# A change to a kernel

A Trainium2 kernel in Tile. Each change is traced through the code before it is run; then its result is given, and at the end why.

## The inputs

From the reference program:

~~~python
D_MODEL = 1024
BATCH = 1
SEQ = 512
DEPTH = 1
CONV_CH = D_MODEL // 2
CONV_WIDTH = 31
N_HEADS = 8
HEAD_DIM = 64
ATTN_WIDTH = N_HEADS * HEAD_DIM
D_FF = ((8 * D_MODEL // 3 + 255) // 256) * 256
Q_BLOCK = 128
EPS = 1e-6
COL_SIZES = (2 * CONV_CH,
             ATTN_WIDTH,
             ATTN_WIDTH,
             ATTN_WIDTH,
             N_HEADS,
             D_MODEL,
             D_MODEL)
IN_COLS = sum(COL_SIZES)
COL_SPLITS = tuple(int(s) for s in np.cumsum(COL_SIZES)[:-1])
kernel_name = "hybrid_conformer_conv_fox_attention_swiglu"
_drawn_inputs = setup_inputs
def setup_inputs(seed: int = 0) -> dict:
    key = jax.random.key(seed)
    ks = jax.random.split(key, 20)
    f32 = jnp.float32
    def nrm(k, shape, fan_in):
        return jax.random.normal(k, shape, f32) * fan_in ** -0.5
    def gain(k, shape):
        return 1.0 + 0.02 * jax.random.normal(k, shape, f32)
    return {
        "x": jax.random.normal(ks[0], (BATCH, SEQ, D_MODEL), f32),
        "g_mix": gain(ks[1], (DEPTH, D_MODEL)),
        "w_in": nrm(ks[2], (DEPTH, D_MODEL, IN_COLS), D_MODEL),
        "b_forget": jax.random.uniform(ks[3], (DEPTH, N_HEADS), f32, 2.0, 5.0),
        "w_dw": nrm(ks[4], (DEPTH, CONV_WIDTH, CONV_CH), CONV_WIDTH),
        "b_dw": 0.02 * jax.random.normal(ks[5], (DEPTH, CONV_CH), f32),
        "g_conv_ln": gain(ks[6], (DEPTH, CONV_CH)),
        "b_conv_ln": 0.02 * jax.random.normal(ks[7], (DEPTH, CONV_CH), f32),
        "w_conv_out": nrm(ks[8], (DEPTH, CONV_CH, D_MODEL), CONV_CH),
        "g_q": gain(ks[9], (DEPTH, HEAD_DIM)),
        "g_k": gain(ks[10], (DEPTH, HEAD_DIM)),
        "w_attn_out": nrm(ks[11], (DEPTH, ATTN_WIDTH, D_MODEL), ATTN_WIDTH),
        "w_out": nrm(ks[12], (DEPTH, D_MODEL, D_MODEL), D_MODEL),
        "g_ffn": gain(ks[13], (DEPTH, D_MODEL)),
        "w_ffn_in": nrm(ks[14], (DEPTH, D_MODEL, 2 * D_FF), D_MODEL),
        "w_ffn_out": nrm(ks[15], (DEPTH, D_FF, D_MODEL), D_FF),
    }
def setup_inputs(seed=0):
    import zlib
    import numpy as np
    out = dict(_drawn_inputs(seed))
    spreads = {}
    factors = {'g_mix': 5.522,
     'b_dw': 10.492,
     'g_conv_ln': 20.209,
     'b_conv_ln': 48.698,
     'g_q': 8.0,
     'g_k': 8.0,
     'g_ffn': 10.351}
    for name, (base, spread) in spreads.items():
        noise = np.random.default_rng([zlib.crc32(name.encode()), seed]).standard_normal(out[name].shape)
        drawn = base * np.exp(spread * noise) if base else spread * noise
        out[name] = __import__('jax').numpy.asarray(drawn.astype(out[name].dtype))
    for name, factor in factors.items():
        out[name] = (out[name] * factor).astype(out[name].dtype)
    return out
~~~

## The kernel

This version passes the check below. Parts that the changes do not touch are left out, as marked.

~~~python
from contextlib import ExitStack, contextmanager
import concourse.bass as bass
import concourse.tile as tile
from concourse import mybir
from concourse._compat import with_exitstack
from concourse.masks import make_causal_mask, make_identity, make_upper_triangular
F32 = mybir.dt.float32
F32R = mybir.dt.float32r
BF16 = mybir.dt.bfloat16
AF = mybir.ActivationFunctionType
ALU = mybir.AluOpType
AX = mybir.AxisListType
P = 128
S = 512
NT = S // P
D = 1024
KT = D // P
CC = 512
NJ = CC // P
CW = 31
H = 8
HD = 64
AW = H * HD
DFF = 2816
NF = DFF // P
EPS = 1e-6
NEG = -1e30
A1, A2, Q0, K0, V0, GA0, GB0 = 0, 512, 1024, 1536, 2048, 2568, 3592
@with_exitstack
def hybrid_layer(ctx, tc, x, g_mix, w_in, b_forget, w_dw, b_dw, g_ln, b_ln, w_conv_out,
                 g_q, g_k, w_attn_out, w_out, g_ffn, w_ffn_in, w_ffn_out, out):
    nc = tc.nc
    A, G = nc.scalar, nc.gpsimd
    x, out = x[0], out[0]
    w_in, w_conv_out, w_attn_out = w_in[0], w_conv_out[0], w_attn_out[0]
    w_out, w_ffn_in, w_ffn_out = w_out[0], w_ffn_in[0], w_ffn_out[0]
    keep = ctx.enter_context(tc.tile_pool(name="keep", bufs=1))
    wp = ctx.enter_context(tc.tile_pool(name="wp", bufs=2))
    big = ctx.enter_context(tc.tile_pool(name="big", bufs=1))
    sm = ctx.enter_context(tc.tile_pool(name="sm", bufs=4))
    ps = ctx.enter_context(tc.tile_pool(name="ps", bufs=4, space=bass.MemoryType.PSUM))
    side = tc.alloc_tile_pool(name="side", bufs=1, side="right", reuse_waits="tile")
    ctx.enter_context(tc.manual_schedule())
    def acc(n=512):
        return ps.tile([P, n], F32, tag="acc", name="acc")
    def mx(n=512):
        return ps.tile([P, n], F32, tag="mx", name="mx")
    def slot(dt=F32, name="s2"):
        return big.tile([P, 542], dt, tag="s2", bufs=26, name=name)
    def g8(dt=F32, name="g8"):
        return side.tile([P, 4, 512], dt, tag="g8", bufs=5, name=name)
    def x4(dt=F32, name="x4"):
        return big.tile([P, D], dt, tag="x4", bufs=4, name=name)
    def wk(dt=F32, name="wk"):
        return big.tile([P, 512], dt, tag="wk", bufs=4, name=name)
    def split(hi, lo, src):
        A.copy(hi, src)
        V.tensor_tensor(lo, src, hi.bitcast(F32), op=ALU.subtract)
    class Line:
        now = 0
        threads = []
# ... lines 62 to 65 left out
        def pe_adds(cls, ns):
            cls.pe += ns
            while cls.filler and cls.ve <= cls.pe - cls.margin:
                ve = cls.ve
                if next(cls.filler, True):
                    cls.filler = None
                cls.ve += min(ve - cls.pe, 0)
        @classmethod
        def ve_adds(cls, ns):
            cls.ve = max(cls.ve, cls.pe) + ns
        @classmethod
        def spawn(cls, gen, delay=0, order=0):
            th = [cls.now + delay, gen, order]
            cls.threads.append(th)
            return th
        @classmethod
        def step(cls, th):
            try:
                th[0] = cls.now + next(th[1])
            except StopIteration:
                cls.threads.remove(th)
        @classmethod
        def tick(cls):
            cls.now += 1
            for th in sorted(cls.threads, key=lambda th: th[2]):
                while th in cls.threads and th[0] <= cls.now:
                    cls.step(th)
        @classmethod
        def join(cls, *ths):
            for th in ths:
                while th in cls.threads:
                    cls.pe = max(cls.pe, cls.ve)
                    cls.step(th)
    class Clocked:
        def __init__(self, engine, adds):
            self.engine, self.adds = engine, adds
        def __getattr__(self, name):
            f = getattr(self.engine, name)
            def call(out, *args, **kw):
                n = 1
                for d in out.shape[1:]:
                    n *= d
                self.adds(name, n, args)
                return f(out, *args, **kw)
            return call
    def v_adds(name, n, args):
        if name in ("tensor_reduce", "bn_stats"):
            n = 512
        Line.ve_adds((66 + n * (8 if name == "reciprocal" else 1)) / 0.96 + 20)
    def t_adds(name, n, args):
        if name == "transpose":
            Line.pe_adds(56 if args[0].dtype == F32R else 107)
        else:
            Line.pe_adds(max(n / 2.4, 107) if args[0].dtype == F32R else n / 0.6)
    V, T = Clocked(nc.vector, v_adds), Clocked(nc.tensor, t_adds)
    plan = []
    def add_group(w, kt, nk, c0, n, pair=None):
        first = len(plan)
        for k0 in range(0, kt, nk):
            plan.append(dict(w=w, k0=k0, nk=nk, c0=c0, n=n, pair=pair))
        return range(first, len(plan))
    ga1 = [add_group(w_in, KT, 4, A1 + j * P, P, A2 + j * P) for j in range(2)]
    ga2 = add_group(w_in, KT, 2, A1 + 256, 256, A2 + 256)
    gq = add_group(w_in, KT, 2, Q0, 512)
# ... lines 130 to 132 left out
    gg = [add_group(w_in, KT, 2, (GA0, GB0)[wh] + g * 512, 512) for wh, g in order_g]
    gya = [add_group(w_attn_out, 4, 2, g * 512, 512) for g in range(2)]
    gyc = [add_group(w_conv_out, 4, 2, g * 512, 512) for g in range(2)]
    go = [add_group(w_out, KT, 2, c * 512, 512) for c in range(2)]
    RAW = 3
    by_dma = [*range(gq[0], gg[0][0]), *range(gg[1][0], gg[-1][-1] + 1)]
    loaded, ready = [], []
    def halves(d):
        return [(0, d["c0"])] + ([(d["n"], d["pair"])] if d["pair"] is not None else [])
    def w_rows(d, c0):
        rows = d["w"][d["k0"] * P:(d["k0"] + d["nk"]) * P, :].rearrange("(k p) c -> p k c", p=P)
        return rows[:, :, c0:c0 + d["n"]]
    def load(i):
        while len(loaded) <= min(i, len(plan) - 1):
            d = plan[len(loaded)]
            n = d["n"]
            cols = n * (1 if d["pair"] is None else 2)
            raw = wp.tile([P, d["nk"], cols], F32, tag="raw", bufs=RAW, name="wraw")
            for at, c0 in halves(d):
                nc.sync.dma_start(raw[:, :, at:at + n], w_rows(d, c0))
            loaded.append(raw)
    def prepare(i):
        while len(ready) <= min(i, len(plan) - 1):
# ... lines 156 to 158 left out
            hi = wp.tile(list(raw.shape), F32R, tag="whi", bufs=3, name="whi")
            lo = wp.tile(list(raw.shape), F32R, tag="wlo", bufs=3, name="wlo")
# ... lines 161 to 169 left out
    def chunk(i):
        prepare(i + 2)
        load(i + 2 + RAW)
        d = plan[i]
        return ready[i][0], ready[i][1], d["k0"], d["nk"]
    def mm3(o, l_hi, l_lo, r_hi, r_lo, first, last):
        T.matmul(o, l_hi, r_hi, start=first, stop=False)
        T.matmul(o, l_hi, r_lo, start=False, stop=False)
        T.matmul(o, l_lo, r_hi, start=False, stop=last)
    def t_block(o, ch, col, r_of, k_end, passes=(0, 1, 2), by_k=True):
        hi, lo, k0, nk = ch
        if by_k and passes == (0, 1, 2):
            order = [(kk, p) for kk in range(nk) for p in passes]
        else:
            order = [(kk, p) for p in passes for kk in range(nk)]
        for kk, p in order:
            T.matmul(o, (hi, hi, lo)[p][:, kk, col:col + P], r_of(k0 + kk)[p == 1],
                     start=k0 + kk == 0 and p == 0, stop=k0 + kk == k_end and p == 2)
    def t_group(group, cols, r_of, done, before=None):
        bank = [acc() for _ in cols]
        k_end = plan[group[-1]]["k0"] + plan[group[-1]]["nk"] - 1
        for i in group:
            ch = chunk(i)
            if before:
                before(i)
            for s, col in enumerate(cols):
                t_block(bank[s], ch, col, r_of, k_end)
                if i == group[-1]:
                    done(s, bank)
                Line.tick()
    def n_group(group, l_of, done, tail=1, accs=acc):
        n = plan[group[0]]["n"]
        bank = [accs(n) for _ in range(NT)]
        k_end = plan[group[-1]]["k0"] + plan[group[-1]]["nk"] - 1
        def one(ch, t):
            hi, lo, k0, nk = ch
            for kk in range(nk):
                l_hi, l_lo = l_of(k0 + kk, t)
                mm3(bank[t], l_hi, l_lo, hi[:, kk, :], lo[:, kk, :], k0 + kk == 0, k0 + kk == k_end)
        body, last = group[:len(group) - tail], group[len(group) - tail:]
        for i in body:
            ch = chunk(i)
            for t in range(NT):
                one(ch, t)
                Line.tick()
        prepare(last[0] + 2)
        load(last[0] + 2 + RAW)
        chs = [ready[i] + (plan[i]["k0"], plan[i]["nk"]) for i in last]
        todo = [(t, ch) for t in range(NT) for ch in chs]
        for t, ch in todo:
            one(ch, t)
            if t == NT - 1 and (tail == 1 or ch is not chs[-1]):
                prepare(last[0] + 3 + [c is ch for c in chs].index(True))
            if ch is chs[-1]:
                done(t, bank[t])
            Line.tick()
    def gain_row(g, queue):
        rows = [slot(name="grow")[0:1, :512] for _ in range(2)]
        for c, r_ in enumerate(rows):
            queue.dma_start(r_, g[:, c * 512:(c + 1) * 512])
        return rows
    def gain_bcast(row, bank):
        res = []
        for c in range(2):
            b_ = bank()
            T.matmul(b_, onesr.bitcast(F32)[0:1, :], row[c], start=True, stop=True)
            res.append(b_)
        return res
    row = gain_row(g_mix, nc.sync)
    onesr = keep.tile([P, P], F32R, name="onesr")
    V.memset(onesr.bitcast(F32), 1.0)
    ident = keep.tile([P, P], F32, name="ident")
    make_identity(nc, ident)
    nhalf = keep.tile([P, 32], F32, name="nhalf")
    V.memset(nhalf, -0.5)
    xt = [x4(name=f"x{t}") for t in range(NT)]
    def load_x(t):
        for c in (0, 512):
            nc.sync.dma_start(xt[t][:, c:c + 512], x[t * P:(t + 1) * P, c:c + 512])
# ... lines 249 to 255 left out
    hT_hi = side.tile([P, KT, S], F32R, name="hT_hi")
    hT_lo = side.tile([P, KT, S], F32R, name="hT_lo")
    def rstd(ss, scale, n=1):
        ms = sm.tile([P, n], F32, tag=f"ms{n}", bufs=4 if n == 1 else 2, name="ms")
        V.tensor_scalar(ms, ss, scale, EPS, op0=ALU.mult, op1=ALU.add)
        return power(ms, n)
    def power(ms, n=1):
        r = sm.tile([P, n], F32, tag=f"rs{n}", bufs=4 if n == 1 else 2, name="rs")
        G.tensor_tensor(r, ms, nhalf[:, :n], op=ALU.pow)
        return r
    def half(tl, c):
        return tl[:, c * 512:c * 512 + 512]
    def mean_sq(dst, tl, c):
        junk = wk(BF16, name="junk")
        A.activation(junk, half(tl, c), AF.Square, scale=D ** -0.5, accum_out=dst[:, c:c + 1])
    def rstd2(ms2):
        ms = sm.tile([P, 1], F32, tag="ms1", name="ms")
        V.scalar_tensor_tensor(ms, ms2[:, 0:1], EPS, ms2[:, 1:2], op0=ALU.add, op1=ALU.add)
        return power(ms)
    def x_stats(t):
        ms2 = sm.tile([P, 2], F32, tag="ms2", name="ms2")
        for c in range(2):
            mean_sq(ms2, xt[t], c)
        return rstd2(ms2)
    def transpose4(src):
        pt = mx()
        for k in range(4):
            T.transpose(pt[:, k * P:(k + 1) * P], src[:, k * P:(k + 1) * P], ident)
        return pt
    def to_hT(t, c, pt, hi, lo):
        split(hi[:, c * 4:c * 4 + 4, t * P:(t + 1) * P], lo[:, c * 4:c * 4 + 4, t * P:(t + 1) * P],
              pt.rearrange("p (k c) -> p k c", c=P))
    def x_scale(t, c, inv):
        V.scalar_tensor_tensor(half(xt[t], c), half(xt[t], c), inv, g_ps[c], op0=ALU.mult, op1=ALU.mult)
    def x_rest(t):
        for c in range(2):
            x_scale(t, c, inv[t])
        yield 3
        for c in range(2):
            to_hT(t, c, transpose4(half(xt[t], c)), hT_hi, hT_lo)
    apad = [None] * NJ
    def conv_in(j, p1, p2, c0=0, n=S):
        sg = wk(name="sg")
        A.activation(sg[:, :n], p2, AF.Sigmoid)
        V.tensor_tensor(apad[j][:, 30 + c0:30 + c0 + n], p1, sg[:, :n], op=ALU.mult)
    for j in range(NJ):
        apad[j] = slot(name=f"apad{j}")
        G.memset(apad[j][:, :30], 0.0)
    def first_pairs(groups, r_hi, r_lo, late, done, early=None):
        (a0, a1), (b0, b1) = groups
        def ahead(i):
            prepare(i)
            load(i + RAW)
        ahead(a0)
        banks = {}
# ... lines 311 to 336 left out
    inv = [x_stats(0), None, None, None]
    x_scale(0, 0, inv[0])
    pt0 = [transpose4(half(xt[0], 0))]
    inv[1] = x_stats(1)
# ... lines 341 to 349 left out
    def x_second():
        pt = transpose4(half(xt[1], 1))
        prepare(1)
        ms2 = sm.tile([P, 2], F32, tag="ms2", name="ms2")
        mean_sq(ms2, xt[2], 0)
        to_hT(1, 1, pt, hT_hi, hT_lo)
        mean_sq(ms2, xt[2], 1)
        inv[2] = rstd2(ms2)
        inv[3] = x_stats(3)
# ... lines 359 to 361 left out
    identr = side.tile([P, P], F32R, name="identr")
    A.copy(identr, ident)
    prm_n = big.tile([34, CC], F32, tag="wk", bufs=4, name="prm_n")
# ... lines 365 to 368 left out
    gqk = side.tile([P, 2, HD], F32, name="gqk")
    G.dma_start(gqk[:, 0, :], g_q.broadcast_to([P, HD]))
    G.dma_start(gqk[:, 1, :], g_k.broadcast_to([P, HD]))
    bf = side.tile([P, H], F32, name="bf")
    G.dma_start(bf, b_forget.broadcast_to([P, H]))
    tri = big.tile([P, P], F32, tag="wk", bufs=4, name="tri")
    make_upper_triangular(nc, tri, 1.0, diag=True)
    mask = side.tile([P, S], F32, name="mask")
    G.memset(mask, 0.0)
    make_causal_mask(nc, mask[:, 384:512], NEG)
    trir = side.tile([P, P], F32R, name="trir")
    prm = side.tile([P, NJ, 34], F32, name="prm")
# ... lines 381 to 390 left out
    def conv():
        for js in ((0, 1), (2, 3)):
            for tap in range(CW):
                for j in js:
                    yield False
                    if tap == 0:
                        V.tensor_scalar(cv[j][:, :S], apad[j][:, 0:S], prm[:, j, 0:1], prm[:, j, CW:CW + 1],
                                        op0=ALU.mult, op1=ALU.add)
                    else:
                        V.scalar_tensor_tensor(cv[j][:, :S], apad[j][:, tap:tap + S], prm[:, j, tap:tap + 1],
                                               cv[j][:, :S], op0=ALU.mult, op1=ALU.add)
    Line.filler = conv()
    def conv_done(s, bank):
        if s % 2:
            conv_in(2 + s // 2, bank[s - 1], bank[s])
    t_group(ga2, [0, 256, 128, 384], h_r, conv_done)
    def qk_done(dst):
        def done(t, b):
            A.copy(dst[:, t, :], b)
        return done
    def qk_norm(dst, gain):
        ssh = sm.tile([P, NT * H], F32, tag="ssh", bufs=2, name="ssh")
# ... lines 413 to 417 left out
        inv = rstd(ssh, 1.0 / HD, NT * H)
# ... lines 419 to 433 left out
    fz = side.tile([P, NT, H], F32, name="fz")
    def v_done(g):
        def done(t, b):
            raw = wk(name="v")
            n = 256 + H * g
            A.copy(raw[:, :n], b[:, :n])
            if g == 1:
                V.tensor_tensor(fz[:, t, :], raw[:, 256:256 + H], bf, op=ALU.add)
            src = raw[:, :256].rearrange("p (q b d) -> p q b d", b=2, d=HD)
            for odd in range(2):
                A.copy(v4(t, g)[:, :, odd, odd, :], src[:, :, odd, :])
            for odd in range(2):
                G.tensor_tensor(v4(t, g)[:, :, odd, 1 - odd, :], src[:, :, odd, :],
                                v4(t, g)[:, :, odd, odd, :].bitcast(F32), op=ALU.subtract)
        return done
    c_q = side.tile([P, NT, H, 2], F32R, name="c_q")
    c_k = side.tile([P, NT, H, 2], F32R, name="c_k")
# ... lines 451 to 453 left out
        az, e, t1, t2, sr, lf, pre, c_n = (part(scr, i) for i in range(8))
        V.tensor_scalar(az, fz, -1.0, None, op0=ALU.mult)
        V.tensor_tensor(az, az, fz, op=ALU.max)
        A.activation(e, az, AF.Exp, scale=-1.0)
        yield 2
        V.tensor_scalar(az, fz, 0.0, None, op0=ALU.min)
        V.tensor_scalar(t1, e, 2.0, None, op0=ALU.add)
        V.reciprocal(t1, t1)
        V.tensor_tensor(t1, t1, e, op=ALU.mult)
        V.tensor_tensor(t2, t1, t1, op=ALU.mult)
# ... lines 464 to 466 left out
        V.scalar_tensor_tensor(sr, sr, 1.0, t1, op0=ALU.add, op1=ALU.mult)
# ... lines 468 to 477 left out
        T.matmul(co, trir, fl2(lf_hi), start=True, stop=False)
        T.matmul(co, trir, fl2(lf_lo), start=False, stop=False)
        T.matmul(co, onesr, fl2(pr_hi), start=False, stop=False)
        T.matmul(co, onesr, fl2(pr_lo), start=False, stop=True)
# ... lines 482 to 488 left out
    for i in range(2):
        a_ = side.tile([P, NT, 196], F32R, name=f"sq{i}")
        b_ = side.tile([P, NT, 132], F32R, name=f"sk{i}")
# ... lines 492 to 495 left out
    OT = [None] * 4
    def h_split(h):
        hs = slice(h * HD, (h + 1) * HD)
        sq, sk = sq_t[h % 2], sk_t[h % 2]
        A.copy(sk[:, :, 64:128], kn[:, :, hs])
        A.copy(sq[:, :, 0:64], qn[:, :, hs])
        A.copy(sq[:, :, 64:128], sq[:, :, 0:64].bitcast(F32))
        G.tensor_tensor(sk[:, :, 0:64], kn[:, :, hs], sk[:, :, 64:128].bitcast(F32), op=ALU.subtract)
        G.tensor_tensor(sq[:, :, 128:192], qn[:, :, hs], sq[:, :, 0:64].bitcast(F32), op=ALU.subtract)
    def h_aug(h):
        G.tensor_copy(sq_t[h % 2][:, :, 192:194], c_q[:, :, h, :].bitcast(F32))
        G.tensor_copy(sk_t[h % 2][:, :, 130:132], c_k[:, :, h, :].bitcast(F32))
    def h_tr(src, c0, n, copy):
        pt = mx()
        for t in range(NT):
            T.transpose(pt[:n, t * P:(t + 1) * P].bitcast(F32R), src[:, t, c0:c0 + n], identr)
        o = slot(F32R, "qkt")
        copy(o[:n, :S], pt[:n, :])
        return o
    where = {0: (0, 0), 1: (1, 0), 2: (2, 0), 3: (2, 256)}
    def h_scores(ops):
        k1, q1, k2, q2 = ops
        banks = {3: mx(), 2: mx(), 1: mx()}
        banks[0] = banks[2]
# ... lines 520 to 530 left out
        for i in (3, 2, 1, 0):
            n = (i + 1) * P
            pr = wk(name="p")
            nm = sm.tile([P, 1], F32, tag="nm", name="nm")
            V.tensor_tensor_reduce(pr[:, :n], sp[i], mask[:, 512 - n:], -1.0, 3.0e38,
                                   op0=ALU.add, op1=ALU.min, accum_out=nm)
            rsum = sm.tile([P, 1], F32, tag="rsum", name="rsum")
# ... lines 538 to 540 left out
        for i in (3, 2, 1, 0):
            n = (i + 1) * P
            rinv = sm.tile([P, 1], F32, tag="rinv", name="rinv")
# ... lines 544 to 547 left out
        banks = {}
# ... lines 549 to 559 left out
    def h_out(h, banks):
        pv = mx()
        todo = [(kb, 0) for kb in range(NT)] + [(kb, 1) for kb in reversed(range(NT))]
        for kb, w in todo:
# ... lines 564 to 569 left out
        if h % 2 == 0:
            OT[h // 2] = big.tile([P, 2, S], F32R, tag="x4", bufs=4, name="OT")
        rs = slice((h % 2) * HD, (h % 2 + 1) * HD)
        rl = slice((1 - h % 2) * HD, (2 - h % 2) * HD)
        o_ = wk(name="o")
# ... lines 575 to 578 left out
    def h_operands(h):
        sq, sk = sq_t[h % 2], sk_t[h % 2]
        k1 = h_tr(sk, 0, 128, A.copy)
        q1 = h_tr(sq, 0, 128, V.tensor_copy)
        yield 1
        k2 = h_tr(sk, 64, 68, A.copy)
        q2 = h_tr(sq, 128, 68, A.copy)
        if h + 1 < H:
            h_split(h + 1)
            h_aug(h + 1)
        return k1, q1, k2, q2
    def attention():
        while any(th in Line.threads for th in (qn_th, kn_th, fg_th)):
# ... lines 592 to 612 left out
    for (wh, g), grp in zip(order_g, gg):
# ... lines 614 to 616 left out
    aT = []
    def gate_sigmoid(wh):
        for g in range(2):
            for s in range(4):
                A.activation(gate[wh, g][:, s, :], gate[wh, g][:, s, :], AF.Sigmoid)
                yield s % 2
    def conv_norm():
        lnt = []
        def normalise(t):
            pt, mv, r = lnt[t]
            ln = slot(name="ln")[:, :S]
            V.tensor_scalar(ln, pt, mv[:, 0:1], r, op0=ALU.subtract, op1=ALU.mult)
            lnt[t] = ln
        for t in range(NT):
# ... lines 631 to 633 left out
            st = sm.tile([P, 6], F32, tag="bst", name="bst")
            V.bn_stats(st, pt)
            mv = sm.tile([P, 2], F32, tag="mv", name="mv")
# ... lines 637 to 654 left out
    Line.filler = None
    sig_th = Line.spawn(gate_sigmoid(1))
    def ya_done(g):
        def done(s, bank):
            V.tensor_tensor(gate[1, g][:, s, :], bank[s], gate[1, g][:, s, :], op=ALU.mult)
        return done
    merged, m_ths = [], []
    def m_split(g, s, hi, lo):
        A.copy(hi[:, :S], gate[0, g][:, s, :])
        yield 1 + g
        V.tensor_tensor(lo[:, :S], gate[0, g][:, s, :], hi[:, :S].bitcast(F32), op=ALU.subtract)
    def yc_done(g):
        def done(s, bank):
            V.tensor_tensor(gate[0, g][:, s, :], bank[s], gate[0, g][:, s, :], op=ALU.mult)
            (V if g else G).tensor_tensor(gate[0, g][:, s, :], gate[0, g][:, s, :], gate[1, g][:, s, :], op=ALU.add)
            hi, lo = slot(F32R, "mhi"), slot(F32R, "mlo")
            merged.append((hi, lo))
            m_ths.append(Line.spawn(m_split(g, s, hi, lo), 1 - g))
        return done
# ... lines 674 to 684 left out
    x1 = []
# ... lines 686 to 689 left out
    g_bc2 = []
    ms2 = [sm.tile([P, 2], F32, tag="ms2", name="ms2") for _ in range(NT)]
    norm_th = [None] * NT
    def o_done(c):
        def done(t, b):
            V.tensor_tensor(half(x1[t], c), half(x1[t], c), b, op=ALU.add)
            mean_sq(ms2[t], x1[t], c)
            if c == 0 and t == 2:
                Line.spawn(gain2(), 4)
            if c == 1:
                norm_th[t] = Line.spawn(norm2(t), 1, order=-t)
        return done
    def gain2():
        for b_ in gain_bcast(row, mx):
            g_bc2.append(slot(name="gffn")[:, :S])
            A.copy(g_bc2[-1], b_)
        yield 0
# ... lines 707 to 710 left out
    side = tc.alloc_tile_pool(name="ffn", bufs=1, side="right", reuse_waits="tile")
    KH = KT // 2
    def rw8(shape, dt=F32, name="rw8"):
        return side.tile(shape, dt, tag="rw8", bufs=4, name=name)
    raws = {}
    def ffn_load(f):
        raw = rw8([P, 2, KT, P], name="wf")
        for u in range(2):
            c0 = u * DFF + f * P
            nc.sync.dma_start(raw[:, u], w_ffn_in[:, c0:c0 + P].rearrange("(k p) c -> p k c", p=P))
        raws[f] = raw
    bop = {q: [side.tile([P, KH, 256], F32R, name=f"b{q}{w}") for w in "hl"] for q in range(7)}
    B11, B21, B22, T1, T2, T3, T4 = range(7)
    hr = [rw8([P, 2, KH, 256], name="hr") for _ in range(2)]
    ffn_load(0)
    ffn_load(1)
    def norm2(t):
        inv = rstd2(ms2[t])
        yield 1
        hh = [wk(name="h2"), wk(name="h2")]
        for c in range(2):
            V.scalar_tensor_tensor(hh[c], half(x1[t], c), inv, g_bc2[c], op0=ALU.mult, op1=ALU.mult)
        th, pos = divmod(t, 2)
        cs = slice(pos * P, pos * P + P)
        for c in range(2):
            yield 2
            pt = transpose4(hh[c]).rearrange("p (k c) -> p k c", c=P)
            q = {(0, 0): B11, (1, 0): B21, (1, 1): B22}.get((c, th))
            if q is None:
                A.copy(hr[th][:, c, :, cs], pt)
            else:
                hi, lo = bop[q]
                split(hi[:, :, cs], lo[:, :, cs], pt)
                A.copy(hr[th][:, c, :, cs], pt)
        if th:
            b11, b21, b12, b22 = (hr[w][:, c, :, cs] for w, c in ((0, 0), (0, 1), (1, 0), (1, 1)))
            t1, t2, t3, t4 = (slot(name="tq")[:, :S].rearrange("p (k c) -> p k c", c=P) for _ in range(4))
            V.tensor_tensor(t1, b12, b11, op=ALU.subtract)
            V.tensor_tensor(t2, b22, t1, op=ALU.subtract)
            G.tensor_tensor(t3, b22, b12, op=ALU.subtract)
            for q, tq in ((T2, t2), (T1, t1)):
                split(bop[q][0][:, :, cs], bop[q][1][:, :, cs], tq)
            V.tensor_tensor(t4, b21, t2, op=ALU.subtract)
            yield 1
            for q, tq in ((T3, t3), (T4, t4)):
                split(bop[q][0][:, :, cs], bop[q][1][:, :, cs], tq)
    seq = [(f, p) for p in (1, 2) for f in (0, 1)]
    for a in range(0, NF, 2):
        nxt = [a + 2, a + 3] if a + 2 < NF else []
        for p, fs in ((6, (a, a + 1)), (5, (a, a + 1)), (7, (a, a + 1)), (1, nxt), (4, (a, a + 1)),
                      (3, (a, a + 1)), (2, nxt)):
            seq += [(f, p) for f in fs]
    B_OF = {1: B11, 2: B21, 3: B22, 4: T4, 5: T1, 6: T2, 7: T3}
    NS = len(seq)
    sums, ops_ = {}, {}
    def quarter(f, r, c):
        return raws[f][:, r, c * KH:(c + 1) * KH, :]
    def first_sum(f):
        sums[f, 5] = s1 = slot(name="ws")[:, :S].rearrange("p (k c) -> p k c", c=P)
        G.tensor_tensor(s1, quarter(f, 1, 0), quarter(f, 1, 1), op=ALU.add)
    def w_sum(n):
        f, p = seq[n]
        tmp = lambda: slot(name="ws")[:, :S].rearrange("p (k c) -> p k c", c=P)
        if p == 4 and f + 2 < NF:
            first_sum(f + 2)
        elif p == 6:
            sums[f, 6] = s2 = tmp()
            V.tensor_tensor(s2, sums[f, 5], quarter(f, 0, 0), op=ALU.subtract)
        elif p == 5:
            sums[f, 7] = s3 = quarter(f, 1, 0)
            G.tensor_tensor(s3, quarter(f, 0, 0), s3, op=ALU.subtract)
        elif p == 7:
            sums[f, 3] = s4 = quarter(f, 0, 1)
            V.tensor_tensor(s4, s4, sums[f, 6], op=ALU.subtract)
    def w_src(f, p):
        return {1: lambda: quarter(f, 0, 0), 2: lambda: quarter(f, 0, 1), 4: lambda: quarter(f, 1, 1)}.get(
            p, lambda: sums[f, p])()
    op_n = [0]
    def w_hi(n):
        f, p = seq[n]
        if n < 4:
            o = [slot(F32R, "wo")[:, :S].rearrange("p (k c) -> p k c", c=P) for _ in range(2)]
        else:
            tag = ("raw", "whi", "wlo")[op_n[0] % 3]
            op_n[0] += 1
            o_ = wp.tile([P, 2, KH, P], F32R, tag=tag, bufs=3, name="wo")
            o = [o_[:, 0], o_[:, 1]]
        ops_[n] = o
        A.copy(o[0], w_src(f, p))
    def w_lo(n):
        f, p = seq[n]
        hi, lo = ops_[n]
        (G if p in (3, 7) else V).tensor_tensor(lo, w_src(f, p), hi.bitcast(F32), op=ALU.subtract)
        if p == 3 and f + 4 < NF:
            ffn_load(f + 4)
    act = [None] * NF
    X, Y, Z, ct = {}, {}, {}, {}
    def product(n):
        f, p = seq[n]
        hi, lo = ops_.pop(n)
        bh, bl = bop[B_OF[p]]
        if p == 1:
            X[f] = acc(256)
        elif p == 2:
            Z[f] = mx(256)
        elif p == 5:
            Y[f] = mx(256)
        o = Z[f] if p == 2 else Y[f] if p in (3, 5) else X[f]
        for w in range(3):
            for k in range(KH):
                T.matmul(o, (hi, hi, lo)[w][:, k, :], (bh, bl, bh)[w][:, k, :],
                         start=p in (1, 2, 5) and w + k == 0, stop=w == 2 and k == KH - 1,
                         skip_group_check=p not in (1, 2, 5))
    def pair_tile(key, f):
        if f % 2 == 0:
            ct[key] = wk(name="ct")
        return ct[key][:, (f % 2) * 256:(f % 2) * 256 + 256]
    c11, c12, c22 = {}, {}, {}
    def combine(n):
        f, p = seq[n]
        if p == 1:
            c11[f] = pair_tile("c11", f)
            A.copy(c11[f], X[f])
        elif p == 2:
            V.tensor_tensor(c11[f], Z[f], c11[f], op=ALU.add)
            A.activation(c11[f], c11[f], AF.Silu)
        elif p == 6:
            c12[f] = pair_tile("c12", f)
            A.copy(c12[f], X[f])
        elif p == 7:
            c22[f] = pair_tile("c22", f)
            A.copy(c22[f], X[f])
            V.tensor_tensor(c22[f], Y[f], c22[f], op=ALU.add)
        elif p == 4:
            act[f] = slot(name="act")[:, :S]
            V.tensor_tensor(act[f][:, :256], c11[f], X[f], op=ALU.mult)
        elif p == 3:
            V.tensor_tensor(c12[f], Y[f], c12[f], op=ALU.add)
            A.activation(c12[f], c12[f], AF.Silu)
            G.tensor_tensor(act[f][:, 256:], c12[f], c22[f], op=ALU.mult)
    done_ = dict(s=0, h=0, l=0)
    LEAD = dict(s=10, h=6, l=5)
    def prep_to(n):
        for key, fn in (("s", w_sum), ("h", w_hi), ("l", w_lo)):
            while done_[key] <= min(n + LEAD[key], NS - 1) and (n >= 4 or seq[done_[key]][0] < 2):
                fn(done_[key])
                done_[key] += 1
    def prep_first():
        yield 0
        for n in range(4):
            if n < 2:
                first_sum(n)
            w_hi(n)
            w_lo(n)
            yield 2
        done_.update(s=4, h=4, l=4)
    down, acts = {}, {}
    def down_load(k):
        raw = wp.tile([P, D], F32, tag="raw", bufs=3, name="wd")
        nc.sync.dma_start(raw, w_ffn_out[k * P:(k + 1) * P, :])
        down[k] = [raw]
    def down_split(k):
        raw, = down[k]
        hi = wp.tile([P, D], F32R, tag="whi", bufs=3, name="wdh")
        lo = wp.tile([P, D], F32R, tag="wlo", bufs=3, name="wdl")
        split(hi, lo, raw)
        down[k] = hi, lo
    def act_split(k):
        a_ = rw8([P, 2, S], F32R, name="a2")
        split(a_[:, 0], a_[:, 1], act[k])
        acts[k] = a_
    first_ths = Line.spawn(prep_first(), 2)
    n_group(go[1], m_l, o_done(1), tail=3)
    Line.join(first_ths, norm_th[0], norm_th[1])
    for n in range(NS):
        if n == 4:
            Line.join(norm_th[2], norm_th[3])
            ffn_load(2)
            ffn_load(3)
        prep_to(n)
        if n >= NS - 4:
            i = n - NS + 4
            if i < 2:
                down_load(i)
            else:
                down_split(i - 2)
                act_split(i - 2)
        product(n)
        combine(n)
        if n < 4:
            Line.tick()
            Line.tick()
    banks = [(acc, acc, mx, mx)[i % 4]() for i in range(8)]
    for k in range(NF):
        for i in range(k + 1, min(k + 3, NF)):
            if i not in down:
                down_load(i)
        if k + 1 < NF and len(down[k + 1]) == 1:
            down_split(k + 1)
            act_split(k + 1)
        hi, lo = down[k]
        for i in range(8):
            t, c = divmod(i, 2)
            ts, cs = slice(t * P, (t + 1) * P), slice(c * 512, (c + 1) * 512)
            mm3(banks[i], acts[k][:, 0, ts], acts[k][:, 1, ts], hi[:, cs], lo[:, cs], k == 0, k == NF - 1)
            if k == NF - 1:
                V.tensor_tensor(x1[t][:, cs], x1[t][:, cs], banks[i], op=ALU.add)
                nc.sync.dma_start(out[t * P:(t + 1) * P, cs], x1[t][:, cs])
    side.release()
_INS = ["x", "g_mix", "w_in", "b_forget", "w_dw", "b_dw", "g_conv_ln", "b_conv_ln", "w_conv_out",
        "g_q", "g_k", "w_attn_out", "w_out", "g_ffn", "w_ffn_in", "w_ffn_out"]
_OUTS = [((1, 512, 1024), "float32")]
def kernel(**inputs):
# ... lines 924 to 927 left out
    arrays, args = {}, []
    for name in _INS:
        a = _np.ascontiguousarray(inputs[name])
        arrays[f"in_{name}_dram"] = a
        args.append(nc.dram_tensor(f"in_{name}_dram", a.shape, mybir.dt.from_np(a.dtype), kind="ExternalInput").ap())
    for i, (shape, dtype) in enumerate(_OUTS):
        dt = mybir.dt.from_np(_np.dtype(dtype))
        args.append(nc.dram_tensor(f"out_{i}_dram", shape, dt, kind="ExternalOutput").ap())
# ... lines 936 to 940 left out
~~~

## The check

Each version is built for the chip and then run in the instruction-level simulator with its race detector on. The run must end, and the outputs must be finite and agree with the reference within bounds. A version can fail by a data race, a semaphore race, a deadlock, NaN or inf, wrong values, a read of memory that it has not written, or a refusal by the build. The simulator fills memory that was never written with NaN and refuses most reads of bytes that still belong to an earlier tile. Tile gives a tile its slot at its first write; tiles of one tag take their slots in the order in which the code first writes them, while other ready work may be reordered; a deadlock over slots is found when the kernel is built.

## Change 1, to the kernel above

~~~diff
--- before.py
+++ after.py
@@ -135,7 +135,7 @@
     gyc = [add_group(w_conv_out, 4, 2, g * 512, 512) for g in range(2)]
     go = [add_group(w_out, KT, 2, c * 512, 512) for c in range(2)]
     RAW = 3
-    by_dma = [*range(gq[0], gg[0][0]), *range(gg[1][0], gg[-1][-1] + 1)]
+    by_dma = range(ga2[0], len(plan))
     loaded, ready = [], []
     def halves(d):
         return [(0, d["c0"])] + ([(d["n"], d["pair"])] if d["pair"] is not None else [])
@@ -710,209 +710,263 @@
     side.release()
     side = tc.alloc_tile_pool(name="ffn", bufs=1, side="right", reuse_waits="tile")
     KH = KT // 2
-    def rw8(shape, dt=F32, name="rw8"):
-        return side.tile(shape, dt, tag="rw8", bufs=4, name=name)
-    raws = {}
-    def ffn_load(f):
-        raw = rw8([P, 2, KT, P], name="wf")
-        for u in range(2):
-            c0 = u * DFF + f * P
-            nc.sync.dma_start(raw[:, u], w_ffn_in[:, c0:c0 + P].rearrange("(k p) c -> p k c", p=P))
-        raws[f] = raw
-    bop = {q: [side.tile([P, KH, 256], F32R, name=f"b{q}{w}") for w in "hl"] for q in range(7)}
+    NP = NF // 2
+    def f4(dt=F32, name="f4"):
+        return side.tile([P, KH, 256], dt, tag="f4", bufs=23, name=name)
+    op_n = [0]
+    def wp4(dt=F32R, name="wo"):
+        tag = ("raw", "whi", "wlo")[op_n[0] % 3]
+        op_n[0] += 1
+        return wp.tile([P, KH, 256], dt, tag=tag, bufs=3, name=name)
+    def w_quarter(m, u, c):
+        c0 = u * DFF + m * 256
+        return w_ffn_in[c * 512:(c + 1) * 512, c0:c0 + 256].rearrange("(k p) c -> p k c", p=P)
+    WHERE = {"A11": (0, 0), "A12": (0, 1), "A21": (1, 0), "A22": (1, 1)}
+    wq = {}
+    def f_load(m, key):
+        if m >= NP:
+            return
+        wq[m, key] = t = f4(name="w" + key)
+        nc.sync.dma_start(t, w_quarter(m, *WHERE["A21" if key == "S1" else key]))
+        if key == "S1":
+            G.dma_start(t, w_quarter(m, 1, 1), accum_op=ALU.add)
+    def f_sum(m, key):
+        a, b, = {"S2": ("S1", "A11"), "S3": ("A11", "A21"), "S4": ("A12", "A11")}[key]
+        o = {"S2": "A11", "S3": "A21", "S4": "A12"}[key]
+        V.tensor_tensor(wq[m, o], wq[m, a], wq[m, b], op=ALU.subtract)
+    SRC = {1: "A11", 2: "A12", 3: "A12", 4: "A22", 5: "S1", 6: "A11", 7: "A21"}
+    ops_ = {}
+    def w_neg(m, p, alloc=wp4):
+        lo = alloc(F32R, "wl")
+        ops_[m, p] = [None, lo]
+        A.activation(lo, wq[m, SRC[p]], AF.Copy, scale=-1.0)
+        G.dma_start(lo, w_quarter(m, *WHERE[SRC[p]]), accum_op=ALU.add)
+    def w_hi(m, p, alloc=wp4):
+        src = wq[m, SRC[p]]
+        if p == 4:
+            hi = src.bitcast(F32R)
+        else:
+            hi = alloc(F32R, "wh")
+        A.copy(hi, src)
+        if p in (1, 2, 4):
+            ops_[m, p][0] = hi
+        else:
+            ops_[m, p] = [hi, src.bitcast(F32R)]
+    def w_lo(m, p):
+        hi, lo = ops_[m, p]
+        V.tensor_tensor(lo, lo.bitcast(F32), hi.bitcast(F32), op=ALU.subtract)
+    seq = [(0, 1), (0, 2), (1, 1), (1, 2),
+           (0, 5), (0, 6), (1, 5), (0, 7), (1, 6), (0, 4), (1, 7), (0, 3), (2, 1), (1, 4), (2, 2), (1, 3)]
+    for m in range(2, NP):
+        seq += [s_ for s_ in ((m, 5), (m, 6), (m + 1, 1), (m, 7), (m + 1, 2), (m, 4), (m, 3)) if s_[0] < NP]
+    at = {s_: n for n, s_ in enumerate(seq)}
+    NS = len(seq)
+    todo = [[] for _ in range(NS)]
+    def plan_for(m, p, lead, fn, *args):
+        if (m, p) in at:
+            todo[max(at[m, p] - lead, 0)].append((fn, args))
     B11, B21, B22, T1, T2, T3, T4 = range(7)
-    hr = [rw8([P, 2, KH, 256], name="hr") for _ in range(2)]
-    ffn_load(0)
-    ffn_load(1)
+    B_OF = {1: B11, 2: B21, 3: B22, 4: T4, 5: T1, 6: T2, 7: T3}
+    bop = {}
+    def b_op(q):
+        if q not in bop:
+            bop[q] = f4(F32R, "bh"), f4(F32R, "bl")
+        return bop[q]
+    for key in ("A11", "A12", "S1", "A21", "A22"):
+        f_load(0, key)
+        if key[:2] == "A1":
+            f_load(1, key)
+    def k4(t):
+        return t[:, :S].rearrange("p (k c) -> p k c", c=P)
+    h_raw = {}
     def norm2(t):
         inv = rstd2(ms2[t])
         yield 1
         hh = [wk(name="h2"), wk(name="h2")]
-        for c in range(2):
-            V.scalar_tensor_tensor(hh[c], half(x1[t], c), inv, g_bc2[c], op0=ALU.mult, op1=ALU.mult)
         th, pos = divmod(t, 2)
         cs = slice(pos * P, pos * P + P)
-        for c in range(2):
-            yield 2
-            pt = transpose4(hh[c]).rearrange("p (k c) -> p k c", c=P)
-            q = {(0, 0): B11, (1, 0): B21, (1, 1): B22}.get((c, th))
-            if q is None:
-                A.copy(hr[th][:, c, :, cs], pt)
-            else:
-                hi, lo = bop[q]
-                split(hi[:, :, cs], lo[:, :, cs], pt)
-                A.copy(hr[th][:, c, :, cs], pt)
-        if th:
-            b11, b21, b12, b22 = (hr[w][:, c, :, cs] for w, c in ((0, 0), (0, 1), (1, 0), (1, 1)))
-            t1, t2, t3, t4 = (slot(name="tq")[:, :S].rearrange("p (k c) -> p k c", c=P) for _ in range(4))
-            V.tensor_tensor(t1, b12, b11, op=ALU.subtract)
-            V.tensor_tensor(t2, b22, t1, op=ALU.subtract)
-            G.tensor_tensor(t3, b22, b12, op=ALU.subtract)
-            for q, tq in ((T2, t2), (T1, t1)):
-                split(bop[q][0][:, :, cs], bop[q][1][:, :, cs], tq)
-            V.tensor_tensor(t4, b21, t2, op=ALU.subtract)
-            yield 1
-            for q, tq in ((T3, t3), (T4, t4)):
-                split(bop[q][0][:, :, cs], bop[q][1][:, :, cs], tq)
-    seq = [(f, p) for p in (1, 2) for f in (0, 1)]
-    for a in range(0, NF, 2):
-        nxt = [a + 2, a + 3] if a + 2 < NF else []
-        for p, fs in ((6, (a, a + 1)), (5, (a, a + 1)), (7, (a, a + 1)), (1, nxt), (4, (a, a + 1)),
-                      (3, (a, a + 1)), (2, nxt)):
-            seq += [(f, p) for f in fs]
-    B_OF = {1: B11, 2: B21, 3: B22, 4: T4, 5: T1, 6: T2, 7: T3}
-    NS = len(seq)
-    sums, ops_ = {}, {}
-    def quarter(f, r, c):
-        return raws[f][:, r, c * KH:(c + 1) * KH, :]
-    def first_sum(f):
-        sums[f, 5] = s1 = slot(name="ws")[:, :S].rearrange("p (k c) -> p k c", c=P)
-        G.tensor_tensor(s1, quarter(f, 1, 0), quarter(f, 1, 1), op=ALU.add)
-    def w_sum(n):
-        f, p = seq[n]
-        tmp = lambda: slot(name="ws")[:, :S].rearrange("p (k c) -> p k c", c=P)
-        if p == 4 and f + 2 < NF:
-            first_sum(f + 2)
+        def scale(c):
+            V.scalar_tensor_tensor(hh[c], half(x1[t], c), inv, g_bc2[c], op0=ALU.mult, op1=ALU.mult)
+        def turn(c):
+            pt = transpose4(hh[c])
+            h_raw[t, c] = k4(slot(name="hr"))
+            A.copy(h_raw[t, c], k4(pt))
+        def t_split(q, src):
+            split(b_op(q)[0][:, :, cs], b_op(q)[1][:, :, cs], src)
+        def sub(o, a, b):
+            V.tensor_tensor(o, a, b, op=ALU.subtract)
+        scale(0)
+        scale(1)
+        if th == 0:
+            for c, q in ((0, B11), (1, B21)):
+                yield 2
+                turn(c)
+                t_split(q, h_raw[t, c])
+            return
+        yield 1000
+        turn(0)
+        t1 = h_raw[t - 2, 0]
+        sub(t1, h_raw[t, 0], t1)
+        t_split(T1, t1)
+        yield 1000
+        turn(1)
+        yield 1000
+        b22 = h_raw[t, 1]
+        t2, t3, t4 = k4(slot(name="t2")), h_raw[t, 0], h_raw[t - 2, 1]
+        sub(t2, b22, t1)
+        t_split(T2, t2)
+        yield 1000
+        sub(t3, b22, t3)
+        t_split(T3, t3)
+        yield 1000
+        sub(t4, t4, t2)
+        t_split(T4, t4)
+        yield 1000
+        t_split(B22, b22)
+    act = [None] * NF
+    X, Y, Z = {}, {}, {}
+    def product(m, p):
+        hi, lo = ops_.pop((m, p))
+        bh, bl = bop[B_OF[p]]
+        new = p in (1, 2, 5)
+        if p == 1:
+            X[m] = acc()
+        elif p == 2:
+            Z[m] = mx()
+        elif p == 5:
+            Y[m] = mx()
+        o = Z[m] if p == 2 else Y[m] if p in (3, 5) else X[m]
+        for f in range(2):
+            fs = slice(f * P, f * P + P)
+            for w in range(3):
+                for k in range(KH):
+                    first = new and f + w + k == 0
+                    T.matmul(o[:, f * 256:f * 256 + 256], (hi, hi, lo)[w][:, k, fs], (bh, bl, bh)[w][:, k, :],
+                             start=first, stop=w == 2 and k == KH - 1, skip_group_check=not (new and f == 0))
+    c11, c12, c22 = {}, {}, {}
+    def combine(m, p):
+        if p == 1:
+            c11[m] = wk(name="c11")
+            A.copy(c11[m], X[m])
+        elif p == 2:
+            V.tensor_tensor(c11[m], Z[m], c11[m], op=ALU.add)
+            A.activation(c11[m], c11[m], AF.Silu)
         elif p == 6:
-            sums[f, 6] = s2 = tmp()
-            V.tensor_tensor(s2, sums[f, 5], quarter(f, 0, 0), op=ALU.subtract)
-        elif p == 5:
-            sums[f, 7] = s3 = quarter(f, 1, 0)
-            G.tensor_tensor(s3, quarter(f, 0, 0), s3, op=ALU.subtract)
+            c12[m] = wk(name="c12")
+            A.copy(c12[m], X[m])
         elif p == 7:
-            sums[f, 3] = s4 = quarter(f, 0, 1)
-            V.tensor_tensor(s4, s4, sums[f, 6], op=ALU.subtract)
-    def w_src(f, p):
-        return {1: lambda: quarter(f, 0, 0), 2: lambda: quarter(f, 0, 1), 4: lambda: quarter(f, 1, 1)}.get(
-            p, lambda: sums[f, p])()
-    op_n = [0]
-    def w_hi(n):
-        f, p = seq[n]
-        if n < 4:
-            o = [slot(F32R, "wo")[:, :S].rearrange("p (k c) -> p k c", c=P) for _ in range(2)]
-        else:
-            tag = ("raw", "whi", "wlo")[op_n[0] % 3]
-            op_n[0] += 1
-            o_ = wp.tile([P, 2, KH, P], F32R, tag=tag, bufs=3, name="wo")
-            o = [o_[:, 0], o_[:, 1]]
-        ops_[n] = o
-        A.copy(o[0], w_src(f, p))
-    def w_lo(n):
-        f, p = seq[n]
-        hi, lo = ops_[n]
-        (G if p in (3, 7) else V).tensor_tensor(lo, w_src(f, p), hi.bitcast(F32), op=ALU.subtract)
-        if p == 3 and f + 4 < NF:
-            ffn_load(f + 4)
-    act = [None] * NF
-    X, Y, Z, ct = {}, {}, {}, {}
-    def product(n):
-        f, p = seq[n]
-        hi, lo = ops_.pop(n)
-        bh, bl = bop[B_OF[p]]
-        if p == 1:
-            X[f] = acc(256)
-        elif p == 2:
-            Z[f] = mx(256)
-        elif p == 5:
-            Y[f] = mx(256)
-        o = Z[f] if p == 2 else Y[f] if p in (3, 5) else X[f]
-        for w in range(3):
-            for k in range(KH):
-                T.matmul(o, (hi, hi, lo)[w][:, k, :], (bh, bl, bh)[w][:, k, :],
-                         start=p in (1, 2, 5) and w + k == 0, stop=w == 2 and k == KH - 1,
-                         skip_group_check=p not in (1, 2, 5))
-    def pair_tile(key, f):
-        if f % 2 == 0:
-            ct[key] = wk(name="ct")
-        return ct[key][:, (f % 2) * 256:(f % 2) * 256 + 256]
-    c11, c12, c22 = {}, {}, {}
-    def combine(n):
-        f, p = seq[n]
-        if p == 1:
-            c11[f] = pair_tile("c11", f)
-            A.copy(c11[f], X[f])
-        elif p == 2:
-            V.tensor_tensor(c11[f], Z[f], c11[f], op=ALU.add)
-            A.activation(c11[f], c11[f], AF.Silu)
-        elif p == 6:
-            c12[f] = pair_tile("c12", f)
-            A.copy(c12[f], X[f])
-        elif p == 7:
-            c22[f] = pair_tile("c22", f)
-            A.copy(c22[f], X[f])
-            V.tensor_tensor(c22[f], Y[f], c22[f], op=ALU.add)
+            c22[m] = slot(name="c22")[:, :S]
+            A.copy(c22[m], X[m])
+            V.tensor_tensor(c22[m], Y[m], c22[m], op=ALU.add)
         elif p == 4:
-            act[f] = slot(name="act")[:, :S]
-            V.tensor_tensor(act[f][:, :256], c11[f], X[f], op=ALU.mult)
+            for i in range(2):
+                act[2 * m + i] = slot(name="act")[:, :S]
+                hs = slice(i * 256, i * 256 + 256)
+                V.tensor_tensor(act[2 * m + i][:, :256], c11[m][:, hs], X[m][:, hs], op=ALU.mult)
         elif p == 3:
-            V.tensor_tensor(c12[f], Y[f], c12[f], op=ALU.add)
-            A.activation(c12[f], c12[f], AF.Silu)
-            G.tensor_tensor(act[f][:, 256:], c12[f], c22[f], op=ALU.mult)
-    done_ = dict(s=0, h=0, l=0)
-    LEAD = dict(s=10, h=6, l=5)
-    def prep_to(n):
-        for key, fn in (("s", w_sum), ("h", w_hi), ("l", w_lo)):
-            while done_[key] <= min(n + LEAD[key], NS - 1) and (n >= 4 or seq[done_[key]][0] < 2):
-                fn(done_[key])
-                done_[key] += 1
+            V.tensor_tensor(c12[m], Y[m], c12[m], op=ALU.add)
+            A.activation(c12[m], c12[m], AF.Silu)
+            for i in range(2):
+                hs = slice(i * 256, i * 256 + 256)
+                V.tensor_tensor(act[2 * m + i][:, 256:], c12[m][:, hs], c22[m][:, hs], op=ALU.mult)
     def prep_first():
         yield 0
-        for n in range(4):
-            if n < 2:
-                first_sum(n)
-            w_hi(n)
-            w_lo(n)
-            yield 2
-        done_.update(s=4, h=4, l=4)
+        w_neg(0, 1), w_hi(0, 1)
+        yield 2
+        w_neg(0, 2, f4), w_hi(0, 2, f4)
+        yield 2
+        w_neg(1, 1, f4), w_hi(1, 1, f4)
+        f_sum(0, "S3")
+        yield 2
+        f_sum(0, "S2")
+        w_neg(1, 2, f4), w_hi(1, 2, f4)
+        yield 1
+        f_sum(0, "S4")
+        w_hi(0, 5), w_lo(0, 5)
+        yield 1
+        f_load(1, "S1")
+        f_load(1, "A21")
+    def one(n):
+        product(*seq[n])
+        combine(*seq[n])
     down, acts = {}, {}
+    def d_rows(k):
+        return w_ffn_out[k * P:(k + 1) * P, :]
     def down_load(k):
-        raw = wp.tile([P, D], F32, tag="raw", bufs=3, name="wd")
-        nc.sync.dma_start(raw, w_ffn_out[k * P:(k + 1) * P, :])
-        down[k] = [raw]
+        if k < NF:
+            raw = wp.tile([P, D], F32, tag="raw", bufs=3, name="wd")
+            nc.sync.dma_start(raw, d_rows(k))
+            down[k] = raw
     def down_split(k):
-        raw, = down[k]
-        hi = wp.tile([P, D], F32R, tag="whi", bufs=3, name="wdh")
-        lo = wp.tile([P, D], F32R, tag="wlo", bufs=3, name="wdl")
-        split(hi, lo, raw)
-        down[k] = hi, lo
+        if k < NF:
+            raw = down[k]
+            hi = wp.tile([P, D], F32R, tag="whi", bufs=3, name="wdh")
+            lo = wp.tile([P, D], F32R, tag="wlo", bufs=3, name="wdl")
+            A.activation(lo, raw, AF.Copy, scale=-1.0)
+            G.dma_start(lo, d_rows(k), accum_op=ALU.add)
+            A.copy(hi, raw)
+            down[k] = hi, lo
     def act_split(k):
-        a_ = rw8([P, 2, S], F32R, name="a2")
-        split(a_[:, 0], a_[:, 1], act[k])
-        acts[k] = a_
-    first_ths = Line.spawn(prep_first(), 2)
+        if k < NF:
+            hi, lo = f4(F32R, "ah"), f4(F32R, "al")
+            hi, lo = (t.rearrange("p k c -> p (k c)")[:, :S] for t in (hi, lo))
+            split(hi, lo, act[k])
+            acts[k] = hi, lo
+    for m in range(NP):
+        if m > 1:
+            for p in (1, 2):
+                plan_for(m, p, 5, w_neg, m, p)
+                plan_for(m, p, 3, w_hi, m, p)
+        plan_for(m, 4, 5, w_neg, m, 4)
+        plan_for(m, 4, 3, w_hi, m, 4)
+        if m > 0:
+            plan_for(m, 5, 4, f_sum, m, "S3")
+            plan_for(m, 5, 3, f_sum, m, "S2")
+            plan_for(m, 5, 3, f_sum, m, "S4")
+        for p in (5, 6, 7, 3):
+            if (m, p) != (0, 5):
+                plan_for(m, p, 3, w_hi, m, p)
+                plan_for(m, p, 3, w_lo, m, p)
+    after = {}
+    for m in range(NP):
+        after[m, 5] = (m + 1, "A22")
+        after[m, 6] = (m + 2, "A11")
+        after[m, 7] = (m + 2, "A12")
+        after[m, 4] = (m + 2, "S1")
+        after[m, 3] = (m + 2, "A21")
+    first_th = Line.spawn(prep_first(), 1)
     n_group(go[1], m_l, o_done(1), tail=3)
-    Line.join(first_ths, norm_th[0], norm_th[1])
+    Line.join(first_th, norm_th[0], norm_th[1])
+    n2, n3 = (lambda: Line.step(norm_th[2])), (lambda: Line.step(norm_th[3]))
+    tokens = {0: (n2,), 1: (n2,), 2: (n3, n3, n2), 3: (n3, n2), 4: (n3, n2), 5: (n3, n2), 6: (n3,)}
     for n in range(NS):
-        if n == 4:
-            Line.join(norm_th[2], norm_th[3])
-            ffn_load(2)
-            ffn_load(3)
-        prep_to(n)
+        for th in tokens.get(n, ()):
+            if th is n2 and norm_th[2] in Line.threads or th is n3 and norm_th[3] in Line.threads:
+                th()
+        for fn, args in todo[n]:
+            fn(*args)
+        one(n)
+        if seq[n] in after:
+            f_load(*after[seq[n]])
         if n >= NS - 4:
             i = n - NS + 4
-            if i < 2:
+            if i < 3:
                 down_load(i)
-            else:
-                down_split(i - 2)
+            if i > 0:
+                down_split(i - 1)
+            if i > 1:
                 act_split(i - 2)
-        product(n)
-        combine(n)
-        if n < 4:
-            Line.tick()
-            Line.tick()
     banks = [(acc, acc, mx, mx)[i % 4]() for i in range(8)]
     for k in range(NF):
-        for i in range(k + 1, min(k + 3, NF)):
-            if i not in down:
-                down_load(i)
-        if k + 1 < NF and len(down[k + 1]) == 1:
-            down_split(k + 1)
-            act_split(k + 1)
+        down_load(k + 3)
+        if k > 0:
+            down_split(k + 2)
+        act_split(k + 2)
         hi, lo = down[k]
         for i in range(8):
             t, c = divmod(i, 2)
             ts, cs = slice(t * P, (t + 1) * P), slice(c * 512, (c + 1) * 512)
-            mm3(banks[i], acts[k][:, 0, ts], acts[k][:, 1, ts], hi[:, cs], lo[:, cs], k == 0, k == NF - 1)
+            mm3(banks[i], acts[k][0][:, ts], acts[k][1][:, ts], hi[:, cs], lo[:, cs], k == 0, k == NF - 1)
             if k == NF - 1:
                 V.tensor_tensor(x1[t][:, cs], x1[t][:, cs], banks[i], op=ALU.add)
                 nc.sync.dma_start(out[t * P:(t + 1) * P, cs], x1[t][:, cs])
~~~

### Trace

1. The hunks, in order.
- `by_dma` becomes `range(ga2[0], len(plan))`. This adds `ga2`, `gg[0]`, `gya`, `gyc` and `go` to a set that only `prepare` can consume.
- Pool `ffn`: tag `rw8` and the 14 named `bop` tiles go, and tag `f4` ([P,4,256], bufs=23) replaces them. `wp4` rotates over `raw`/`whi`/`wlo` (3 slots each).
- `f_load`, `f_sum`, `w_neg`, `w_hi`, `w_lo`: weights come as quarters, with accumulating GpSimd DMAs and in-place `lo` tiles.
- `norm2`: token operands are made in stepped pieces from `s2` slots.
- `product`/`combine`: one 512-column PSUM tile holds two 256-column halves.
- `seq`, `todo`, `after`, `tokens`: a new order over 11 pairs.
- Down projection: `lo` is made by DMA, and `acts` moves into `f4`.

2. `by_dma`. The deciding lines of `prepare` are left out, so this hunk gets no verdict.

3. Space. The old pool held 4×8 KiB + 14×4 KiB = 88 KiB per partition, and the new one holds 23×4 KiB = 92 KiB. `wp4` tiles are 4 KiB, no larger than `whi` already. The total cannot be formed because lines are left out.

4. Accumulating DMAs. `G.dma_start(lo, w_quarter(...), accum_op=ALU.add)` has a float32r destination. The Trainium skill, "DMA: Bandwidth & Descriptors", states that such a destination always casts, and that cast and accumulate both belong to the GpSimd queue. All three new sites use `G`. Each destination is written first, by `A.activation(lo, ...)` or by the `nc.sync` load of `S1`, and Tile orders the accesses to that tile.

5. In-place order. `f_sum` computes S3 = A11−A21 into A21, S2 = S1−A11 into A11, and S4 = A12−S2 into A12.
- For m=0, `w_neg`/`w_hi` of (0,1) and (0,2) precede the three sums. S2 precedes `w_lo(0, 5)`, which overwrites S1.
- For m=1, `at[1,5]`=6, so S3 is in `todo[2]`, and S2 and S4 are in `todo[3]` ahead of `w_hi(1,5)`.
- For m=3, `at[3,1]`=18, `at[3,2]`=20 and `at[3,5]`=23. A11 is copied at n=13 and 15, S3 follows at 19 and S2 at 20. `w_hi(3,2)` at 17 precedes S4 at 20.
- `f_load(3,"A11")` follows n=8, "A12" n=10, "S1" n=13 and "A21" n=15, each before its first use.

The values match the old Winograd sums.

6. PSUM halves. `first = new and f + w + k == 0` starts only the f=0 half. The Trainium skill, "PSUM — Partial Sum Buffer", states that this clears the written-bits of the whole bank, so later groups in disjoint columns overwrite on their first write. The f=1 half (columns 256–511) is therefore correct. X accumulates p = 1, 6, 7, 4 and Y accumulates p = 5, 3, in `seq` order.

7. Token steps. After its first step at spawn, `norm2(2)` and `norm2(3)` each need one tick step (scale) and six more.
- `norm_th[2]` is spawned at the ninth tail tick and runs its scale step inside `n_group`. It then gets six `n2` calls at n=0..5.
- `norm_th[3]` is spawned at the twelfth tick with delay 1, where it runs `rstd2` and yields 1. It then gets seven `n3` calls: scale and T1 at n=2, `turn(1)` at n=3, T2 at 4, T3 at 5, and T4 at 6.
- That lists six steps up to n=6, if the calls are counted right. The calls are n=2 (2), 3, 4, 5, 6, which is six calls, not seven.
- They run: scale, T1, `turn(1)`, T2 (n=4), T3 (n=5), T4 (n=6). This corrects the count above. The last piece, `t_split(B22, b22)`, needs a seventh call.

8. Does a tick supply the missing step? The count depends on the timing at spawn.
- `Line.spawn(norm2(t), 1, order=-t)` sets `th[0] = now+1`. The `Line.tick()` right after `done` makes `now+1`, so the thread runs `rstd2` and `yield 1` sets `th[0] = now+2`.
- With `tail=3` and `go[1]` of 4 chunks, `todo` holds 12 entries, and t=3 with the last chunk is the final entry. No tick follows it in `n_group`.
- `Line.join(first_th, norm_th[0], norm_th[1])` calls `step` only on the named threads and never `tick`.
- The new main loop has dropped both `Line.tick()` calls and `Line.join(norm_th[2], norm_th[3])`.

So thread 3 stands at `yield 1` when n=0 begins.

9. Segments of `norm2(3)` after `yield 1`, each ended by a `yield 1000`:
- (a) `scale(0)`, `scale(1)`
- (b) `turn(0)`, T1
- (c) `turn(1)`
- (d) T2
- (e) T3
- (f) T4
- (g) `t_split(B22, b22)`, then the generator ends

`tokens` holds `n3` at 2 (twice), 3, 4, 5 and 6, which runs (a) to (f). Segment (g) is never run for t=3.

Thread 2 is spawned at the ninth entry, and the tenth tick runs (a). Its `n2` calls at 0, 1, 2, 3, 4, 5 run (b) to (g).

10. Earlier uses of token operands. T1 is needed at n=4, and both halves exist by n=2. T2 is needed at n=5, written at n=2 and n=4. T3 is needed at n=7, written at 3 and 5. T4 is needed at n=9, written at 4 and 6. All four are whole before their first read.

11. B22. `b_op(B22)` is created at n=5 by thread 2 with pos=0, so `cs` = 0:128. Columns 128:256 of `bh` and `bl` belong to t=3 and are never written. `bop[B22]` exists, so the lookup raises no error. `seq[11]` = (0,3) reads `(bh, bl, bh)[w][:, k, :]` over all 256 columns. The first matmul of n=11 therefore reads unwritten bytes of the `f4` slot.

12. Whose bytes are they? The count of `f4` tiles by first write, up to n=5:
- 7 initial loads
- 6 from `w_neg`/`w_hi` with `f4`
- S1 and A21 for m=1
- 2 each for B11, B21, T1, T2, T3, T4

That is 27 before B22, more than 23 slots. B22 thus takes a reused slot, and its upper columns still belong to an earlier tile. The simulator refuses such a read.

13. Could `f4` deadlock first? At the join, 7+6+2+4 = 19 tiles are live.
- T1 at n=0 makes 21, and T2 at n=2 makes 23.
- The (0,2) pair is released after n=1 and the (1,1) pair after n=2, which serves T3 at n=3.
- The (1,2) pair is released after n=3 and serves T4 at n=4.
- S1 of m=0 frees after n=4 and goes to `f_load(1,"A22")`, which is first read in `todo[8]`.
- B22 at n=5 then needs two slots with all 23 live. The next releases are A11(0) after `product(0,6)` at n=5 and S1(1) after n=6.
- `A.copy` into B22 hi waits for product n=5. That product needs T2's t=3 half, written at n=4, so its inputs do not depend on the waiting copy. However, `split`'s `V.tensor_tensor` into B22 lo needs a second slot.
- That slot comes from `product(1,5)` at n=6, whose operands were made at n=3. Its `mx` bank looks free, and it needs neither queue, so this appears to resolve.
- T4 for t=3 and `w_hi` steps queue behind on those engines, and the later loads wait for A21(0) and later releases. The margin is zero, and a slot cycle here is not excluded.

14. Forecast. The unwritten B22 columns are certain on every schedule and would be met at `product(0, 3)`. A build-time slot deadlock on `f4` is possible and would come earlier, but no cycle was established. A refusal for space (+4 KiB) is less likely. The expected first failure is the refused read of stale bytes.

Verdict before the run: it reads memory that it has not written, or goes out of bounds (chance of passing: 3 in 100).

### Result

The version was refused by the build.

~~~text
ValueError: Not enough space for pool "ffn" with 92 kb per partition, max_allocated=0 in MemoryType.SB. There was 88.59375 kb per partition left
  Pool allocated at kernel.py:711
  line 991, in kernel: hybrid_layer(tc, *args)
~~~

## Why change 1 failed

Another version passed the same check. Against the failing version (the hunks that bear on the fault; 3 others are left out):

~~~diff
--- before.py
+++ after.py
@@ -712,12 +712,14 @@
     KH = KT // 2
     NP = NF // 2
     def f4(dt=F32, name="f4"):
-        return side.tile([P, KH, 256], dt, tag="f4", bufs=23, name=name)
+        return side.tile([P, KH, 256], dt, tag="f4", bufs=22, name=name)
     op_n = [0]
     def wp4(dt=F32R, name="wo"):
         tag = ("raw", "whi", "wlo")[op_n[0] % 3]
         op_n[0] += 1
         return wp.tile([P, KH, 256], dt, tag=tag, bufs=3, name=name)
+    def raw4(dt=F32R, name="wo"):
+        return wp.tile([P, KH, 256], dt, tag="raw", bufs=3, name=name)
     def w_quarter(m, u, c):
         c0 = u * DFF + m * 256
         return w_ffn_in[c * 512:(c + 1) * 512, c0:c0 + 256].rearrange("(k p) c -> p k c", p=P)
@@ -916,38 +912,39 @@
         if m > 1:
             for p in (1, 2):
                 plan_for(m, p, 5, w_neg, m, p)
-                plan_for(m, p, 3, w_hi, m, p)
+                plan_for(m, p, 2, w_hi, m, p)
         plan_for(m, 4, 5, w_neg, m, 4)
-        plan_for(m, 4, 3, w_hi, m, 4)
+        plan_for(m, 4, 2, w_hi, m, 4)
         if m > 0:
             plan_for(m, 5, 4, f_sum, m, "S3")
             plan_for(m, 5, 3, f_sum, m, "S2")
             plan_for(m, 5, 3, f_sum, m, "S4")
         for p in (5, 6, 7, 3):
             if (m, p) != (0, 5):
-                plan_for(m, p, 3, w_hi, m, p)
-                plan_for(m, p, 3, w_lo, m, p)
+                plan_for(m, p, 2, w_hi, m, p)
+                plan_for(m, p, 2, w_lo, m, p)
     after = {}
     for m in range(NP):
-        after[m, 5] = (m + 1, "A22")
-        after[m, 6] = (m + 2, "A11")
-        after[m, 7] = (m + 2, "A12")
-        after[m, 4] = (m + 2, "S1")
-        after[m, 3] = (m + 2, "A21")
+        after[m, 5] = (m + 1, "A21" if m else "A22")
+        after[m, 6] = (m + 2, "A11") if m + 2 < NP else (m + 1, "A22")
+        after[m, 7 if m else 4] = (m + 2, "A12")
+        if 0 < m < NP - 2:
+            after[m, 4] = (m + 1, "A22")
+        after[m, 3] = (m + 2, "S1")
     first_th = Line.spawn(prep_first(), 1)
     n_group(go[1], m_l, o_done(1), tail=3)
     Line.join(first_th, norm_th[0], norm_th[1])
     n2, n3 = (lambda: Line.step(norm_th[2])), (lambda: Line.step(norm_th[3]))
-    tokens = {0: (n2,), 1: (n2,), 2: (n3, n3, n2), 3: (n3, n2), 4: (n3, n2), 5: (n3, n2), 6: (n3,)}
+    tokens = {0: (n2,), 1: (n2,), 2: (n3, n3, n2), 3: (n3, n2), 4: (n3, n2), 5: (n3,), 6: (n3, n2), 7: (n3,)}
     for n in range(NS):
         for th in tokens.get(n, ()):
             if th is n2 and norm_th[2] in Line.threads or th is n3 and norm_th[3] in Line.threads:
                 th()
         for fn, args in todo[n]:
             fn(*args)
+        if n + 2 < NS and seq[n + 2] in after:
+            f_load(*after[seq[n + 2]])
         one(n)
-        if seq[n] in after:
-            f_load(*after[seq[n]])
         if n >= NS - 4:
             i = n - NS + 4
             if i < 3:
~~~

The rule comes from the message: pool `ffn` must fit in the SBUF that the open pools leave, 88.59375 KiB per partition.

An `f4` slot is `[P, KH, 256]` of 4-byte elements, so 4 × 256 × 4 = 4096 B. With `bufs=23` the pool asks for 23 × 4 = 92 KiB, which is 3.40625 KiB too much. The build stops at the pool `tc.alloc_tile_pool(name="ffn", ...)`.

That line also stands in the passing kernel, where only the size protected it. Four `rw8` slots of 8 KiB and 14 `bop` tiles of 4 KiB made 88 KiB, 0.59375 KiB under the figure in the message.

The repair line `tag="f4", bufs=22` gives 22 × 4 = 88 KiB. This cures the overflow and does not merely silence a check. Whether `bufs=22` alone leaves enough slots for the failing version's order is not run.

The second fault in the trace holds by reading, though it is not run: `norm2(3)` needs seven `n3` steps to reach `t_split(B22, b22)`, and `tokens` gave six. The passing version does not have it, because `7: (n3,)` adds the seventh step.

On a chip. The build refuses this version, so no program exists and nothing reaches a chip.

The trace in hindsight. Step 3 went wrong. It counted 88 and 92 KiB correctly, then closed with "The total cannot be formed because lines are left out." That holds for the exact total, but a lower bound could be formed, and step 14 wrongly called the refusal "less likely".

The printed tags give a lower bound in bytes:
- `keep`: 512 + 512 + 128 = 1152
- `wp`: 9 × 4096 = 36864
- `s2`: 26 × 542 × 4 = 56368
- `x4`: 16384
- `wk`: 8192

These sum to 118960 B. Adding 94208 B for `f4` gives 213168 B, before `sm` or padding. The Trainium skill, "SBUF — State Buffer", gives about 208 KiB usable, which is 212992 B. Unprinted lines can only add to the total.

Step 7's "seven `n3` calls" was false and was corrected there to six. Step 12's "27 before B22" missed `f_load(1, "A22")` after n=4, so the count is 28. Step 13's "all 23 live" at n=5 was false: it named the release of the (0,2) pair after n=1 but did not subtract it, so 21 tiles are live and B22 brings the count to 23. The B22 finding stands, but a refusal at build comes before any read.

To carry over. When a change enlarges an SBUF pool in a kernel that is nearly full, add up the printed tags of every pool open at that point as a lower bound, in bytes, against the roughly 208 KiB usable per partition. If that bound reaches the limit, rank the refusal ahead of any fault that needs a run.
